# A change to a kernel

A Trainium2 kernel in Tile. Each change is traced through the code before it is run; then its result is given, and at the end why.

## The inputs

From the reference program:

~~~python
D_MODEL = 1024
BATCH = 1
SEQ = 512
DEPTH = 2
N_MIXERS = 2
GRID_W = 64
NA_HEADS = 16
NA_HEAD_DIM = D_MODEL // NA_HEADS
NA_WIN_ROWS = 8
NA_WIN_COLS = 16
FN_GROUPS = 8
FN_GROUP_DIM = D_MODEL // FN_GROUPS
D_FF = ((8 * D_MODEL // 3 + 127) // 128) * 128
CONV_W = 3
LN_EPS = 1e-5
ALPHA = (2.0 * DEPTH) ** 0.25
BETA = (8.0 * DEPTH) ** -0.25
N_NA_LAYERS = (DEPTH + 1) // 2
N_FN_LAYERS = DEPTH // 2
kernel_name = "hybrid_natten_fnet_convffn_deepnorm_adaln"
_drawn_inputs = setup_inputs
def setup_inputs(seed: int = 0) -> dict:
    key = jax.random.key(seed)
    ks = jax.random.split(key, 20)
    D, F = D_MODEL, D_FF
    nrm = lambda k, shape, s: jax.random.normal(k, shape, jnp.float32) * s
    x = nrm(ks[0], (BATCH, SEQ, D), 1.0)
    c = nrm(ks[1], (BATCH, D), 1.0)
    ada_w = nrm(ks[2], (DEPTH, D, 6 * D), 0.1 * D ** -0.5)
    ada_b = nrm(ks[3], (DEPTH, 6 * D), 0.01)
    w_qk = nrm(ks[4], (N_NA_LAYERS, D, 2 * D), D ** -0.5)
    w_v = nrm(ks[5], (N_NA_LAYERS, D, D), BETA * D ** -0.5)
    na_w_qkv = jnp.concatenate([w_qk, w_v], axis=-1)
    na_rpb = nrm(ks[6], (N_NA_LAYERS, NA_HEADS, 2 * NA_WIN_ROWS - 1, 2 * NA_WIN_COLS - 1), 0.02)
    na_w_o = nrm(ks[7], (N_NA_LAYERS, D, D), BETA * D ** -0.5)
    fn_w_o = nrm(ks[8], (N_FN_LAYERS, D, D), BETA * D ** -0.5)
    ln1_g = 1.0 + nrm(ks[9], (DEPTH, D), 0.01)
    ln1_b = nrm(ks[10], (DEPTH, D), 0.01)
    ffn_w_up = nrm(ks[11], (DEPTH, D, 2 * F), BETA * D ** -0.5)
    ffn_conv_w = nrm(ks[12], (DEPTH, CONV_W, F), CONV_W ** -0.5)
    ffn_conv_b = nrm(ks[13], (DEPTH, F), 0.01)
    ffn_w_down = nrm(ks[14], (DEPTH, F, D), BETA * F ** -0.5)
    ln2_g = 1.0 + nrm(ks[15], (DEPTH, D), 0.01)
    ln2_b = nrm(ks[16], (DEPTH, D), 0.01)
    return {"x": x, "c": c, "ada_w": ada_w, "ada_b": ada_b,
            "na_w_qkv": na_w_qkv, "na_rpb": na_rpb, "na_w_o": na_w_o, "fn_w_o": fn_w_o,
            "ln1_g": ln1_g, "ln1_b": ln1_b,
            "ffn_w_up": ffn_w_up, "ffn_conv_w": ffn_conv_w, "ffn_conv_b": ffn_conv_b, "ffn_w_down": ffn_w_down,
            "ln2_g": ln2_g, "ln2_b": ln2_b}
def setup_inputs(seed=0):
    import zlib
    import numpy as np
    out = dict(_drawn_inputs(seed))
    spreads = {}
    factors = {'ada_b': 8.0,
     'na_rpb': 64.0,
     'ln1_g': 41.861,
     'ln1_b': 43.613,
     'ffn_conv_b': 32.971,
     'ln2_g': 49.964,
     'ln2_b': 53.336}
    for name, (base, spread) in spreads.items():
        noise = np.random.default_rng([zlib.crc32(name.encode()), seed]).standard_normal(out[name].shape)
        drawn = base * np.exp(spread * noise) if base else spread * noise
        out[name] = __import__('jax').numpy.asarray(drawn.astype(out[name].dtype))
    for name, factor in factors.items():
        out[name] = (out[name] * factor).astype(out[name].dtype)
    return out
~~~

## The kernel

This version passes the check below.

~~~python
import math
from contextlib import ExitStack
import concourse.bass as bass
import concourse.tile as tile
from concourse import mybir
from concourse.bass import AP
from concourse.masks import make_identity
from concourse._compat import with_exitstack
F32 = mybir.dt.float32
F32R = mybir.dt.float32r
AF = mybir.ActivationFunctionType
ALU = mybir.AluOpType
P = 128
D = 1024
KT = D // P
S = 512
ST = S // P
F = 2816
FT = F // P
HEADS = 16
PAIRS = HEADS // 2
HD = 64
GROUPS = 8
DEPTH = 2
ALPHA = (2.0 * DEPTH) ** 0.25
LN_EPS = 1e-5
GELU_C = 0.044715
RPB_W = 32
RPB_H = 15 * RPB_W
RPB_PAD = 32
NBIAS = 264
COL_C = 0
COL_ADAB = 8
COL_LNG = COL_ADAB + DEPTH * 6 * KT
COL_LNB = COL_LNG + DEPTH * 2 * KT
COL_CW = COL_LNB + DEPTH * 2 * KT
COL_CB = COL_CW + DEPTH * 3 * FT
NCOLS = COL_CB + DEPTH * FT
ROW_GATE = 0
ROW_LNG = 4
ROW_LNB = 8
@with_exitstack
def tile_hybrid_encoder(ctx: ExitStack, tc: tile.TileContext, xT, x, cols_d, rows_d, ada0, ada_w, wqk0, wqk, wv,
                        wo, fnwo, up, down, rpb, mask_d, cas_seq, cas_ch, out):
    nc = tc.nc
    V, A, G, T = nc.vector, nc.scalar, nc.gpsimd, nc.tensor
    const = ctx.enter_context(tc.tile_pool(name="const", bufs=1))
    big = ctx.enter_context(tc.tile_pool(name="big", bufs=31))
    wraw = ctx.enter_context(tc.tile_pool(name="wraw", bufs=4))
    wsp = ctx.enter_context(tc.tile_pool(name="wsp", bufs=4))
    tmp = ctx.enter_context(tc.tile_pool(name="tmp", bufs=5))
    sml = ctx.enter_context(tc.tile_pool(name="sml", bufs=6))
    psum = ctx.enter_context(tc.tile_pool(name="psum", bufs=8, space=bass.MemoryType.PSUM))
    def bigt(shape, dtype, name):
        return big.tile(shape, dtype, tag="big", name=name)
    def bank(name, aux=False):
        if aux:
            return psum.tile([P, 512], F32, tag="aux", name=name, bufs=2)
        return psum.tile([P, 512], F32, tag="bank", name=name, bufs=6)
    def after(ins):
        return tc.issue_after(ins.ins)
    def f32(ap):
        return ap.bitcast(F32)
    def mm(o, lhsT, rhs, start, stop):
        return T.matmul(o, lhsT=lhsT, rhs=rhs, start=start, stop=stop)
    def mm3(o, lh, ll, rh, rl, start, stop):
        mm(o, lh, rh, start, False)
        mm(o, lh, rl, False, False)
        return mm(o, ll, rh, False, stop)
    cols = const.tile([P, NCOLS], F32, name="cols")
    nc.sync.dma_start(out=cols, in_=cols_d)
    ident = const.tile([P, P], F32, name="ident")
    make_identity(nc, ident)
    ones_r = const.tile([P, P], F32R, name="ones_r")
    G.memset(f32(ones_r), 1.0)
    mhalf = const.tile([P, 1], F32, name="mhalf")
    G.memset(mhalf, -0.5)
    def adab(l, v):
        o = COL_ADAB + (l * 6 + v) * KT
        return cols[:, o : o + KT]
    def lncol(base, l, i):
        o = base + (l * 2 + i) * KT
        return cols[:, o : o + KT]
    cs = const.tile([P, KT], F32, name="cs")
    ccol = cols[:, COL_C : COL_C + KT]
    A.activation(out=cs, in_=ccol, func=AF.Exp, scale=-1.0)
    V.tensor_scalar(out=cs, in0=cs, scalar1=1.0, scalar2=None, op0=ALU.add)
    V.reciprocal(out=cs, in_=cs)
    V.tensor_tensor(out=cs, in0=cs, in1=ccol, op=ALU.mult)
    def ada_accumulate(l, v, result):
        acc = None
        for k in range(KT):
            raw = wraw.tile([P, D], F32, tag="raw", name=f"ada_{l}_{v}_{k}")
            nc.sync.dma_start(out=raw, in_=ada_w[l, k * P : (k + 1) * P, v * D : (v + 1) * D])
            if k == 0:
                acc = bigt([P, D], F32, f"acc_{l}_{v}")
                V.tensor_scalar(out=acc, in0=raw, scalar1=cs[:, 0:1], scalar2=None, op0=ALU.mult)
            else:
                V.scalar_tensor_tensor(out=acc, in0=raw, scalar=cs[:, k : k + 1], in1=acc, op0=ALU.mult,
                                       op1=ALU.add)
            if k == KT - 1:
                result[(l, v)] = acc
            yield
    def ada_row_sums(acc, name):
        res = []
        for h in range(2):
            a = acc[:, h * 512 : (h + 1) * 512]
            hi = tmp.tile([P, 512], F32R, tag="t", name=f"{name}_hi{h}")
            lo = tmp.tile([P, 512], F32R, tag="t", name=f"{name}_lo{h}")
            A.copy(out=hi, in_=a)
            V.tensor_tensor(out=lo, in0=a, in1=f32(hi), op=ALU.subtract)
            b = bank(f"{name}_{h}", aux=True)
            mm(b, ones_r, hi, True, False)
            mm(b, ones_r, lo, False, True)
            res.append(b)
        return res
    def ada_cols(accs, l, v, name):
        bs = ada_row_sums(accs[(l, v)], name)
        col = sml.tile([P, KT], F32, tag="adacol", name=f"{name}_col")
        for h in range(2):
            t = tmp.tile([P, 4, P], F32, tag="t", name=f"{name}_d{h}")
            V.tensor_tensor(out=t, in0=bs[h].rearrange("p (k q) -> p k q", q=P),
                            in1=ident.unsqueeze(1).to_broadcast([P, 4, P]), op=ALU.mult)
            V.tensor_reduce(out=col[:, 4 * h : 4 * h + 4], in_=t, axis=mybir.AxisListType.X, op=ALU.add)
        V.tensor_tensor(out=col, in0=col, in1=adab(l, v), op=ALU.add)
        return col
    def bcast_row(r, name):
        t = bigt([P, D], F32, name)
        nc.sync.dma_start(out=t, in_=rows_d[r : r + 1, :].to_broadcast([P, D]))
        return t
    def gate_row(accs, l, v, name):
        row = bcast_row(ROW_GATE + 2 * l + (0 if v == 2 else 1), f"{name}_row")
        bs = ada_row_sums(accs[(l, v)], name)
        for h in range(2):
            r = row[:, h * 512 : (h + 1) * 512]
            V.scalar_tensor_tensor(out=r, in0=bs[h], scalar=1.0, in1=r, op0=ALU.add, op1=ALU.add)
        return row
    def modulation(sh, sc, ln, name):
        m = const.tile([P, 2 * KT], F32, name=f"mod_{name}")
        sp, bp = m[:, :KT], m[:, KT:]
        V.tensor_scalar(out=sc, in0=sc, scalar1=1.0, scalar2=None, op0=ALU.add)
        V.tensor_tensor(out=sp, in0=sc, in1=lncol(COL_LNG, *ln), op=ALU.mult)
        V.tensor_tensor(out=bp, in0=sc, in1=lncol(COL_LNB, *ln), op=ALU.mult)
        V.tensor_tensor(out=bp, in0=bp, in1=sh, op=ALU.add)
        return m
    class Stream:
        def __init__(self):
            self.specs, self.raws, self.tiles = [], [], []
        def add(self, src, shape, tag="w", eng=None):
            self.specs.append((src, shape, tag, eng or V))
            return len(self.specs) - 1
        def load(self, upto):
            while len(self.raws) <= min(upto, len(self.specs) - 1):
                i = len(self.raws)
                raw = wraw.tile(self.specs[i][1], F32, tag="raw", name=f"raw{i}")
                nc.sync.dma_start(out=raw, in_=self.specs[i][0])
                self.raws.append(raw)
        def emit(self, upto):
            while len(self.tiles) <= min(upto, len(self.specs) - 1):
                i = len(self.tiles)
                _, shape, tag, eng = self.specs[i]
                self.load(i)
                raw = self.raws[i]
                if tag == "w":
                    hi = wsp.tile(shape, F32R, tag="hi", name=f"hi{i}")
                    lo = wsp.tile(shape, F32R, tag="lo", name=f"lo{i}")
                else:
                    hi = bigt(shape, F32R, f"hi{i}")
                    lo = bigt(shape, F32R, f"lo{i}")
                A.copy(out=hi, in_=raw)
                eng.tensor_tensor(out=lo, in0=raw, in1=f32(hi), op=ALU.subtract)
                self.tiles.append((hi, lo))
        def get(self, i):
            self.emit(i)
            t = self.tiles[i]
            return t
    W = Stream()
    AHEAD = 3
    X = [const.tile([P, D], F32, name=f"x{s}") for s in range(ST)]
    def statistics(s, banks, gate, scale=None):
        st = sml.tile([P, 2, 6], F32, tag="st", name="st")
        for h in range(2):
            c = slice(h * 512, (h + 1) * 512)
            xs = X[s][:, c]
            V.tensor_tensor(out=banks[h], in0=banks[h], in1=gate[:, c], op=ALU.mult)
            if scale is None:
                V.tensor_tensor(out=xs, in0=banks[h], in1=xs, op=ALU.add)
            else:
                V.scalar_tensor_tensor(out=xs, in0=xs, scalar=scale, in1=banks[h], op0=ALU.mult, op1=ALU.add)
            V.bn_stats(out=st[:, h, :], in_=xs)
        mv = sml.tile([P, 2], F32, tag="mv", name="mv")
        V.bn_aggr(out=mv, in_=st)
        ve = sml.tile([P, 1], F32, tag="ve", name="ve")
        V.tensor_scalar(out=ve, in0=mv[:, 1:2], scalar1=LN_EPS, scalar2=None, op0=ALU.add)
        y = sml.tile([P, 1], F32, tag="y", name="y")
        power = G.tensor_tensor(out=y, in0=ve, in1=mhalf, op=ALU.pow)
        q = sml.tile([P, 1], F32, tag="q", name="q")
        V.tensor_scalar(out=q, in0=y, scalar1=y, scalar2=ve, op0=ALU.mult, op1=ALU.mult)
        V.tensor_scalar(out=q, in0=q, scalar1=-0.5, scalar2=1.5, op0=ALU.mult, op1=ALU.add)
        V.tensor_tensor(out=y, in0=y, in1=q, op=ALU.mult)
        return mv, y, power
    def normalise(s, banks, gate, scale=None):
        mv, y, power = statistics(s, banks, gate, scale)
        last = V.tensor_scalar(out=X[s], in0=X[s], scalar1=mv[:, 0:1], scalar2=y, op0=ALU.subtract, op1=ALU.mult)
        return power, last
    def alpha_rows(l, i, name):
        g = bcast_row(ROW_LNG + 2 * l + i, f"{name}_g")
        b = bcast_row(ROW_LNB + 2 * l + i, f"{name}_b")
        A.mul(g, g, ALPHA)
        A.mul(b, b, ALPHA)
        return g, b
    def residual(s, rows):
        V.tensor_tensor(out=X[s], in0=X[s], in1=rows[0], op=ALU.mult)
        V.tensor_tensor(out=X[s], in0=X[s], in1=rows[1], op=ALU.add)
    def new_u(name):
        uh = [bigt([P, 2, S], F32R, f"{name}h{j}") for j in range(4)]
        ul = [bigt([P, 2, S], F32R, f"{name}l{j}") for j in range(4)]
        return uh, ul
    def transpose_tile(s, mod, u):
        uh, ul = u
        c = slice(s * P, (s + 1) * P)
        for h in range(2):
            b = bank("tr", aux=True)
            for j in range(4):
                k = 4 * h + j
                T.transpose(out=b[:, j * P : (j + 1) * P], in_=X[s][:, k * P : (k + 1) * P], identity=ident)
            t = tmp.tile([P, 4, P], F32, tag="t", name="ut")
            for j in range(4):
                k = 4 * h + j
                A.activation(out=t[:, j, :], in_=b[:, j * P : (j + 1) * P], func=AF.Identity,
                             scale=mod[:, k : k + 1], bias=mod[:, KT + k : KT + k + 1])
            for j2 in range(2):
                q = 2 * h + j2
                tv = t[:, 2 * j2 : 2 * j2 + 2, :]
                A.copy(out=uh[q][:, :, c], in_=tv)
                last = V.tensor_tensor(out=ul[q][:, :, c], in0=tv, in1=f32(uh[q][:, :, c]), op=ALU.subtract)
        return last
    iqk, iv0, iv1 = {}, [], []
    iqk0 = []
    for j in range(4):
        iqk0.append(W.add(wqk0[j], [P, 2, 384]))
        iv0.append(W.add(wv[0, j], [P, 2, 512]))
    iqk[1] = [None, W.add(wqk[PAIRS + 1], [P, KT, P])]
    iv1 = [W.add(wv[1, j], [P, 2, 512]) for j in range(4)]
    for p in range(2, PAIRS):
        iqk[p] = [W.add(wqk[p], [P, KT, P]), W.add(wqk[PAIRS + p], [P, KT, P])]
    iwo = [W.add(wo[k * P : (k + 1) * P, :], [P, D], tag="w" if k < 4 else "big") for k in range(KT)]
    iup, idn = {}, {}
    LAST = 8
    iup[0] = [[W.add(up[0, f, j], [P, KT, P]) for j in range(2)] for f in range(FT)]
    idn[0] = [W.add(down[0, f * P : (f + 1) * P, :], [P, D],
                    tag="big" if FT - LAST <= f < FT - LAST + 4 else "w") for f in range(FT)]
    ifn = [W.add(fnwo[k * P : (k + 1) * P, :], [P, D], tag="w" if k < 4 else "big") for k in range(KT)]
    iup[1] = [[W.add(up[1, f, j], [P, KT, P]) for j in range(2)] for f in range(FT)]
    idn[1] = [W.add(down[1, f * P : (f + 1) * P, :], [P, D],
                    tag="big" if FT - LAST <= f < FT - LAST + 4 else "w") for f in range(FT)]
    accs, gates = {}, {}
    u0 = new_u("u0")
    mod0 = const.tile([P, 2 * KT], F32, name="mod0")
    vb = [bank(f"v0_{kb}") for kb in range(4)]
    qb, kb_, qb1 = bank("q0"), bank("k0"), bank("q1", aux=True)
    xt = {}
    def load_chunk(k):
        raws = []
        n = 2 if k == 0 else 4
        for h in range(2):
            raw = bigt([P, 4, 256], F32, f"ada0_{k}_{h}")
            for i in range(0, 4, n):
                nc.sync.dma_start(out=raw[:, i : i + n, :], in_=ada0[k, :, 4 * h + i : 4 * h + i + n, :])
            raws.append(raw)
        if k % 2 == 0:
            xt[k // 2] = bigt([P, 2, S], F32, f"xt{k // 2}")
            if k > 0:
                nc.sync.dma_start(out=xt[k // 2], in_=xT[k // 2])
        if k == 0:
            nc.sync.dma_start(out=xt[0][:, 0, :], in_=xT[0, :, 0, :])
            W.load(iv0[0])
            nc.sync.dma_start(out=xt[0][:, 1, :], in_=xT[0, :, 1, :])
        elif k % 2 == 0:
            W.load(iv0[k // 2])
        return raws
    accq, redq, done = {}, {}, {}
    def cond_first():
        acc, red = tmp.tile([P, 256], F32, tag="t", name="acc00"), bank("red", aux=True)
        for i in range(KT):
            r = raws[0][i // 4][:, i % 4, :]
            if i < 4:
                for b in range(2):
                    mm(red[:, b : b + 1], r[:, b * P : (b + 1) * P], cs[:, i : i + 1], i == 0 and b == 0, False)
            elif i == 4:
                V.tensor_scalar(out=acc, in0=r, scalar1=cs[:, i : i + 1], scalar2=None, op0=ALU.mult)
            else:
                V.scalar_tensor_tensor(out=acc, in0=r, scalar=cs[:, i : i + 1], in1=acc, op0=ALU.mult, op1=ALU.add)
        for b in range(2):
            mm(red[:, b : b + 1], acc[:, b * P : (b + 1) * P], f32(ones_r[:, 0:1]), False, b == 1)
        redq[0] = red
    def cond_accumulate(k):
        pair = tmp.tile([P, 2, 256], F32, tag="t", name="acc0")
        for i in range(KT):
            r, o = raws[k][i // 4][:, i % 4, :], pair[:, i % 2, :]
            if i < 2 and k == 1:
                V.tensor_scalar(out=o, in0=r, scalar1=cs[:, i : i + 1], scalar2=None, op0=ALU.mult)
            elif i < 2:
                A.mul(o, r, cs[:, i : i + 1])
            else:
                V.scalar_tensor_tensor(out=o, in0=r, scalar=cs[:, i : i + 1], in1=o, op0=ALU.mult, op1=ALU.add)
        accq[k] = pair
    def cond_reduce(k):
        pair, red = accq.pop(k), bank("red", aux=True)
        for b in range(2):
            for j in range(2):
                mm(red[:, b : b + 1], pair[:, j, b * P : (b + 1) * P], f32(ones_r[:, 0:1]), j == 0, j == 1)
        redq[k] = red
    def cond_finish(k):
        red = redq.pop(k)
        V.tensor_tensor(out=mod0[:, KT + k : KT + k + 1], in0=red[:, 0:1], in1=adab(0, 0)[:, k : k + 1], op=ALU.add)
        done["mod"] = V.scalar_tensor_tensor(out=mod0[:, k : k + 1], in0=red[:, 1:2], scalar=1.0,
                                             in1=adab(0, 1)[:, k : k + 1], op0=ALU.add, op1=ALU.add)
        x_ = xt[k // 2][:, k % 2, :]
        uh, ul = u0[0][k // 2][:, k % 2, :], u0[1][k // 2][:, k % 2, :]
        scale, bias = mod0[:, k : k + 1], mod0[:, KT + k : KT + k + 1]
        if k == 0:
            t = tmp.tile([P, S], F32, tag="t", name="u00")
            done["act"] = A.activation(out=uh, in_=x_, func=AF.Identity, scale=scale, bias=bias)
            V.tensor_scalar(out=t, in0=x_, scalar1=scale, scalar2=bias, op0=ALU.mult, op1=ALU.add)
            x_ = t
        else:
            A.activation(out=x_, in_=x_, func=AF.Identity, scale=scale, bias=bias)
            done["act"] = A.copy(out=uh, in_=x_)
        return V.tensor_tensor(out=ul, in0=x_, in1=f32(uh), op=ALU.subtract)
    def first_qk(k):
        uh, ul = u0[0][k // 2][:, k % 2, :], u0[1][k // 2][:, k % 2, :]
        wh, wl = (t[:, k % 2, :] for t in W.get(iqk0[k // 2]))
        for n, (w, u) in enumerate(((wh, uh), (wh, ul), (wl, uh))):
            for m, (b, step) in enumerate(((qb, -1), (kb_, 1), (qb1, -1))):
                mm(b, w[:, m * P : (m + 1) * P], u[:, ::step], k == 0 and n == 0, k == KT - 1 and n == 2)
    def first_v(k):
        uh, ul = u0[0][k // 2][:, k % 2, :], u0[1][k // 2][:, k % 2, :]
        vh, vl = W.get(iv0[k // 2])
        for n, (u, w) in enumerate(((uh, vh), (ul, vh), (uh, vl))):
            for kb in range(4):
                mm(vb[kb], u[:, kb * P : (kb + 1) * P], w[:, k % 2, :], k == 0 and n == 0, k == KT - 1 and n == 2)
    raws = [load_chunk(k) for k in range(3)]
    cond_first()
    W.emit(iqk0[0])
    with after(cond_finish(0)):
        cond_accumulate(1)
    with after(done["act"]):
        W.emit(iv0[0])
    for k in range(KT):
        if k + 3 < KT:
            raws.append(load_chunk(k + 3))
        first_qk(k)
        if k + 1 < KT:
            cond_reduce(k + 1)
            cond_finish(k + 1)
        if k % 2 == 0 and k + 2 < KT:
            with after(done["act"]):
                W.emit(iv0[k // 2 + 1])
        if k + 2 < KT:
            with after(done["mod"]):
                cond_accumulate(k + 2)
        first_v(k)
    mask = bigt([P, 2, 256], F32, "mask")
    nc.sync.dma_start(out=mask, in_=mask_d)
    PT = []
    for i in range(2):
        PT.append((bigt([P, 1024], F32R, f"pth{i}"), bigt([P, 1024], F32R, f"ptl{i}")))
    Vt = {}
    QK = {}
    ao = {}
    def evict_split(hi, lo, b, scale=None):
        if scale is None:
            done["act"] = A.copy(out=hi, in_=b)
            done["dve"] = V.tensor_tensor(out=lo, in0=b, in1=f32(hi), op=ALU.subtract)
        else:
            A.mul(hi, b, scale)
            V.scalar_tensor_tensor(out=lo, in0=b, scalar=scale, in1=f32(hi), op0=ALU.mult, op1=ALU.subtract)
    def evict_v(c, banks):
        for kb in range(4):
            t = bigt([P, 1024], F32R, f"v{c}_{kb}")
            t4 = t.rearrange("p (a b c) -> p a b c", b=4, c=64)
            evict_split(t4[:, :, 0:4:3, :], t4[:, :, 1:3, :], banks[kb].rearrange("p (a b c) -> p a b c", b=2, c=64))
            Vt[(c, kb)] = t
    def evict_q(p, qbank):
        q = bigt([P, 2, S], F32R, f"q{p}")
        ends = qbank.rearrange("p (a c) -> p a c", c=64)[:, 0:8:7, :]
        q2 = q.rearrange("p t (a c) -> p t a c", c=64)
        parts = [(q[:, t, 0:384], q2[:, t, 6:8, :]) for t in range(2)]
        for hi, b in zip(parts[0], (qbank[:, 64:448], ends)):
            A.mul(hi, b, HD ** -0.5)
        for hi, lo, b in zip(*parts, (qbank[:, 64:448], ends)):
            V.scalar_tensor_tensor(out=lo, in0=b, scalar=HD ** -0.5, in1=f32(hi), op0=ALU.mult, op1=ALU.subtract)
        return q
    def evict_k(p, kbank):
        k = bigt([P, 2, S], F32R, f"k{p}")
        evict_split(k[:, 0, :], k[:, 1, :], kbank)
        return k
    def proj_qk(p):
        res = []
        for ip in range(2):
            if iqk[p][ip] is None:
                res.append(qb1)
                continue
            b = bank(f"qk{p}_{ip}", aux=True)
            wh, wl = W.get(iqk[p][ip])
            for k in range(KT):
                step = -1 if ip == 0 else 1
                uh, ul = u0[0][k // 2][:, k % 2, ::step], u0[1][k // 2][:, k % 2, ::step]
                mm3(b, wh[:, k, :], wl[:, k, :], uh, ul, k == 0, k == KT - 1)
            res.append(b)
        return res
    def proj_v1():
        banks = [bank(f"v1_{kb}") for kb in range(4)]
        for j in range(4):
            vh, vl = W.get(iv1[j])
            for i in range(2):
                uh, ul = u0[0][j][:, i, :], u0[1][j][:, i, :]
                k = 2 * j + i
                for kb in range(4):
                    c = slice(kb * P, (kb + 1) * P)
                    mm3(banks[kb], uh[:, c], ul[:, c], vh[:, i, :], vl[:, i, :], k == 0, k == KT - 1)
        evict_v(1, banks)
    def qcols(j):
        return lambda t, h, r: t[r, h, (3 - j) * P : (4 - j) * P]
    def kcols(j):
        if j == 0:
            return lambda t, h, r: t[r, h, :].rearrange("p (a c) -> p a c", c=P)[:, 0:4:3, :]
        return lambda t, h, r: t[r, h, (j - 1) * P : (j + 1) * P]
    def make_bias(head):
        bx = tmp.tile([P, NBIAS], F32, tag="bx", name=f"bx{head}", bufs=2)
        for a in range(2):
            off = RPB_PAD + head * RPB_H + 8 * a - 8
            src = AP(tensor=rpb.tensor, offset=rpb.offset + off, ap=[[RPB_W, 8], [1, 8], [1, NBIAS]])
            nc.sync.dma_start(out=bx[64 * a : 64 * a + 64, :], in_=src)
        bm = tmp.tile([P, 2, 256], F32, tag="t", name=f"bm{head}")
        G.tensor_tensor(out=bm[:, 1, :].rearrange("p (m k c) -> p m k c", m=4, c=8),
                        in0=bx[:, 0:256].rearrange("p (k m c) -> p m k c", m=4, c=8),
                        in1=mask[:, 1, :].rearrange("p (m k c) -> p m k c", m=4, c=8), op=ALU.add)
        for h in range(2):
            G.tensor_tensor(out=bm[:, 0, h * P : (h + 1) * P].rearrange("p (m k c) -> p m k c", m=2, c=8),
                            in0=bx[:, 8:264].rearrange("p (k m c) -> p m k c", m=4, c=8)[:, 0:2],
                            in1=mask[:, 0, h * P : (h + 1) * P].rearrange("p (m k c) -> p m k c", m=2, c=8),
                            op=ALU.add)
        return bm
    probs = {}
    def scores(p):
        q, k = QK[p]
        rows = (slice(0, 64), slice(64, P))
        res = []
        for half in range(2):
            b = [bank(f"s{2 * p + hh}_{half}") for hh in range(2)]
            for jj in range(2):
                j = 2 * half + jj
                qc, kc = qcols(j), kcols(j)
                for n, (x, y) in enumerate(((0, 0), (0, 1), (1, 0))):
                    for hh, r in enumerate(rows):
                        mm(b[hh][:, jj * 256 : (jj + 1) * 256], qc(q, x, r), kc(k, y, r), n == 0, n == 2)
            res.append(b)
        return res
    def maxima(p, banks, bm):
        pt = [bigt([P, 4, 256], F32, f"p{2 * p + hh}") for hh in range(2)]
        mx, nmx = ([sml.tile([P, 4], F32, tag=n, name=n) for _ in range(2)] for n in ("mx", "nmx"))
        for half in range(2):
            for hh in range(2):
                for jj in range(2):
                    j = 2 * half + jj
                    V.tensor_tensor_reduce(out=pt[hh][:, j, :], in0=banks[half][hh][:, jj * 256 : (jj + 1) * 256],
                                           in1=bm[hh][:, min(j, 1), :], op0=ALU.add, op1=ALU.max, scale=1.0,
                                           scalar=-3.0e38, accum_out=mx[hh][:, j : j + 1])
        for hh in range(2):
            V.tensor_scalar(out=nmx[hh], in0=mx[hh], scalar1=-1.0, scalar2=None, op0=ALU.mult)
        return pt, nmx
    def softmax(p, hh, pt, nmx):
        rs = sml.tile([P, 4], F32, tag="rs", name="rs")
        for j in range(4):
            A.activation(out=pt[:, j, :], in_=pt[:, j, :], func=AF.Exp, scale=1.0, bias=nmx[:, j : j + 1],
                         accum_out=rs[:, j : j + 1])
        rec = V.reciprocal(out=rs, in_=rs)
        for j in range(4):
            norm = G.tensor_scalar(out=pt[:, j, :], in0=pt[:, j, :], scalar1=rs[:, j : j + 1], scalar2=0.0,
                                   op0=ALU.mult, op1=ALU.add)
        probs[2 * p + hh] = pt
        return rec, norm
    OUT_AT = {0: (0, 64, 256), 1: (64, 256, 512), 2: (192, 512, 768), 3: (320, 768, 960)}
    def transpose_probs(p):
        for hh in range(2):
            head = 2 * p + hh
            pt = probs.pop(head)
            ph, pl = PT[hh]
            b0, b1 = bank(f"pt{head}_0"), bank(f"pt{head}_1")
            for o, j, f in ((b0[:, 128:256], 0, 0), (b0[:, 64:192], 1, 0),
                            (b0[:, 256:384], 2, 0), (b0[:, 384:512], 1, 128),
                            (b1[:, 256:384], 0, 128), (b1[:, 320:448], 3, 128),
                            (b1[:, 0:128], 3, 0), (b1[:, 128:256], 2, 128)):
                T.transpose(out=o, in_=pt[:, j, f : f + P], identity=ident)
            evict_split(ph[:, 64:512], pl[:, 64:512], b0[:, 64:512])
            evict_split(ph[:, 512:960], pl[:, 512:960], b1[:, 0:448])
    def weigh_values(p):
        res = []
        for hh in range(2):
            b = bank(f"av{p}_{hh}")
            h = (2 * p + hh) % 8
            for n, kb in enumerate((0, 3, 1, 2)):
                v = Vt[(p // 4, kb)][:, h * P : (h + 1) * P]
                o, a, e = OUT_AT[kb]
                for m, z in enumerate(PT[hh]):
                    T.matmul(b[:, o : o + e - a], lhsT=v, rhs=z[:, a:e][:, ::-1], start=n == 0 and m == 0,
                             stop=n == 3 and m == 1, skip_group_check=True)
            res.append(b)
        return res
    def evict_values(p, banks):
        t = bigt([P, 2, S], F32R, f"ao{p}")
        for hh, b in enumerate(banks):
            r, r_lo = slice(64 * hh, 64 * hh + 64), slice(64 - 64 * hh, P - 64 * hh)
            bv = b.rearrange("p (h r c) -> p r h c", h=8, c=8)
            tv = t.rearrange("p t (r h c) -> p t r h c", h=8, c=8)
            d = tmp.tile([P, 8, 8, 8], F32, tag="t", name="avd")
            A.copy(out=tv[r, 0], in_=bv[r])
            V.tensor_tensor(out=d[r], in0=bv[r], in1=f32(tv[r, 0]), op=ALU.subtract)
            done["dve"] = V.tensor_tensor(out=tv[r, 1], in0=bv[r_lo], in1=d[r], op=ALU.add)
        ao[p] = t
    ada_list = [(0, 2), (0, 4), (0, 3), (0, 5), (1, 1), (1, 0), (1, 2), (1, 4), (1, 3), (1, 5)]
    def ada_iter():
        for l, v in ada_list:
            yield from ada_accumulate(l, v, accs)
    ada = ada_iter()
    def ada_step(n):
        for _ in range(n):
            next(ada, None)
    QK[0] = evict_q(0, qb), evict_k(0, kb_)
    evict_v(0, vb)
    bm = [make_bias(h) for h in range(2)]
    pt, nmx = maxima(0, scores(0), bm)
    q = evict_q(1, qb1)
    softmax(0, 0, pt[0], nmx[0])
    rec, norm = softmax(0, 1, pt[1], nmx[1])
    QK[1] = q, evict_k(1, proj_qk(1)[1])
    W.emit(iv1[3])
    with after(rec):
        ada_step(12)
    W.emit(iqk[2][1])
    for s in range(ST):
        nc.sync.dma_start(out=X[s], in_=x[s * P : (s + 1) * P, :])
    in_order = ExitStack()
    for i in range(PAIRS - 1):
        if i == 1:
            in_order.enter_context(tc.manual_schedule(engines={mybir.EngineType.DVE, mybir.EngineType.Activation,
                                                               mybir.EngineType.PE, mybir.EngineType.Pool}))
        if i == 0:
            proj_v1()
        else:
            qbank, kbank = proj_qk(i + 1)
            QK[i + 1] = evict_q(i + 1, qbank), evict_k(i + 1, kbank)
        if i == 0:
            gates[(0, 2)] = gate_row(accs, 0, 2, "g1_0")
        transpose_probs(i)
        if i + 2 == PAIRS:
            W.emit(iwo[3])
        bm = [make_bias(h) for h in (2 * i + 2, 2 * i + 3)]
        sbanks = scores(i + 1)
        vbanks = weigh_values(i)
        pt, nmx = maxima(i + 1, sbanks, bm)
        evict_values(i, vbanks)
        softmax(i + 1, 0, pt[0], nmx[0])
        ahead = iqk[i + 3] if i + 3 < PAIRS else iwo[0:2] if i + 3 == PAIRS else [None, None]
        if ahead[0] is not None:
            W.emit(ahead[0])
        ada_step(i > 0)
        rec, norm = softmax(i + 1, 1, pt[1], nmx[1])
        if ahead[1] is not None:
            W.emit(ahead[1])
        ada_step(i > 0)
    in_order.close()
    ob = {}
    def wo_part(s, ks, st, sp):
        if st:
            ob[s] = [bank(f"wo{s}_{h}", aux=s == 0) for h in range(2)]
        c = slice(s * P, (s + 1) * P)
        for h in range(2):
            hs = slice(h * 512, (h + 1) * 512)
            for n, k in enumerate(ks):
                wh, wl = W.get(iwo[k])
                mm3(ob[s][h], ao[k][:, 0, c], ao[k][:, 1, c], wh[:, hs], wl[:, hs], st and n == 0,
                    sp and n == len(ks) - 1)
    def ffn(l, u, rows_in, finish, steps):
        uh, ul = u[0]
        hs = []
        def products(f, bs, half, js=(0, 1)):
            c = slice(0, S) if half is None else slice(256 * half, 256 * half + 256)
            for j in js:
                wh, wl = W.get(iup[l][f][j])
                for k in range(KT):
                    mm3(bs[j][:, c], wh[:, k, :], wl[:, k, :], uh[k // 2][:, k % 2, c], ul[k // 2][:, k % 2, c],
                        k == 0, k == KT - 1)
        def activate(f, bs):
            a, g = bs
            cw = [cols[:, COL_CW + (l * 3 + j) * FT + f :][:, 0:1] for j in range(3)]
            cb = cols[:, COL_CB + l * FT + f :][:, 0:1]
            t = tmp.tile([P, S], F32, tag="t", name="conv")
            A.activation(out=t, in_=a, func=AF.Identity, scale=cw[1], bias=cb)
            V.scalar_tensor_tensor(out=t[:, 1:], in0=a[:, : S - 1], scalar=cw[0], in1=t[:, 1:], op0=ALU.mult,
                                   op1=ALU.add)
            V.scalar_tensor_tensor(out=t[:, : S - 1], in0=a[:, 1:], scalar=cw[2], in1=t[:, : S - 1], op0=ALU.mult,
                                   op1=ALU.add)
            q = tmp.tile([P, S], F32, tag="t", name="gel")
            A.activation(out=q, in_=t, func=AF.Square)
            V.scalar_tensor_tensor(out=q, in0=q, scalar=1.0 / GELU_C, in1=t, op0=ALU.add, op1=ALU.mult)
            A.activation(out=q, in_=q, func=AF.Tanh, scale=GELU_C * math.sqrt(2.0 / math.pi))
            V.scalar_tensor_tensor(out=t, in0=q, scalar=1.0, in1=t, op0=ALU.add, op1=ALU.mult)
            V.scalar_tensor_tensor(out=t, in0=t, scalar=0.5, in1=g, op0=ALU.mult, op1=ALU.mult)
            h = bigt([P, 2, S], F32R, f"h{l}_{f}")
            A.copy(out=h[:, 0, :], in_=t)
            ins = V.tensor_tensor(out=h[:, 1, :], in0=t, in1=f32(h[:, 0, :]), op=ALU.subtract)
            hs.append(h)
            return ins
        mod = u[1]
        finish(0)
        finish(1)
        transpose_tile(0, mod, u[0])
        finish(2)
        transpose_tile(1, mod, u[0])
        power, last = finish(3)
        W.emit(iup[l][1][1])
        pre = [[bank(f"up{f}_{j}") for j in range(2)] for f in range(2)]
        products(0, pre[0], 0, (0, 1))
        transpose_tile(2, mod, u[0])
        products(1, pre[1], 0, (0,))
        split = transpose_tile(3, mod, u[0])
        products(1, pre[1], 0, (1,))
        for f in range(FT):
            if f < 2:
                bs = pre[f]
                products(f, bs, 1)
            else:
                bs = [bank(f"up{f}_{j}") for j in range(2)]
                products(f, bs, None)
            W.emit(iup[l][f][1] + AHEAD if f < FT - 2 else iup[l][FT - 1][1])
            with after(split):
                if 3 <= f < 3 + ST:
                    residual(f - 3, rows_in)
                steps(f)
            split = activate(f, bs)
        return hs
    def down_proj(l, hs, order, steps, finish):
        bs = {s: [bank(f"dn{s}_{h}", aux=s == order[0]) for h in range(2)] for s in order}
        n0 = FT - LAST
        for f in range(n0):
            W.emit(idn[l][f] + AHEAD)
            wh, wl = W.get(idn[l][f])
            for s in order:
                c = slice(s * P, (s + 1) * P)
                for h in range(2):
                    cs_ = slice(h * 512, (h + 1) * 512)
                    mm3(bs[s][h], hs[f][:, 0, c], hs[f][:, 1, c], wh[:, cs_], wl[:, cs_], f == 0, False)
            steps(f)
        W.emit(idn[l][FT - 1])
        for s in order:
            c = slice(s * P, (s + 1) * P)
            for h in range(2):
                cs_ = slice(h * 512, (h + 1) * 512)
                for f in range(n0, FT):
                    wh, wl = W.get(idn[l][f])
                    mm3(bs[s][h], hs[f][:, 0, c], hs[f][:, 1, c], wh[:, cs_], wl[:, cs_], False, f == FT - 1)
            finish(s, bs[s])
    W.emit(iwo[5])
    wo_part(0, range(4), True, False)
    wo_part(1, range(4), True, False)
    transpose_probs(PAIRS - 1)
    wo_part(2, range(4), True, False)
    evict_values(PAIRS - 1, weigh_values(PAIRS - 1))
    with after(norm):
        W.emit(iwo[KT - 1])
    m1 = modulation(ada_cols(accs, 0, 3, "sh2_0"), ada_cols(accs, 0, 4, "sc2_0"), (0, 0), "ffn0")
    wo_part(3, range(4), True, False)
    W.emit(iup[0][0][1])
    rows = alpha_rows(0, 0, "ln1_0")
    def finish_wo(s):
        wo_part(s, range(4, KT), False, True)
        return normalise(s, ob[s], gates[(0, 2)], ALPHA)
    fst = {}
    def steps_up0(f):
        if 2 < f < 19:
            ada_step(2)
        if f == 8:
            gates[(0, 5)] = gate_row(accs, 0, 5, "g2_0")
        if f == 12:
            fst["sc"] = ada_cols(accs, 1, 1, "sc1_1")
        if f == FT - 1:
            W.emit(idn[0][0] + 1)
        if f == 16:
            m = modulation(ada_cols(accs, 1, 0, "sh1_1"), fst["sc"], (0, 1), "fn")
            fst["mod"] = m
            fst["scale"] = const.tile([P, KT], F32, name="sp_f")
            V.tensor_scalar(out=fst["scale"], in0=m[:, :KT], scalar1=1.0 / S, scalar2=None, op0=ALU.mult)
    hs = ffn(0, (new_u("u1"), m1), rows, finish_wo, steps_up0)
    mod_f, sp_f = fst["mod"], fst["scale"]
    eo = {}
    def split_const(src, shape, name):
        raw = wraw.tile(shape, F32, tag="raw", name=f"{name}_raw")
        nc.sync.dma_start(out=raw, in_=src)
        hi = bigt(shape, F32R, f"{name}_h")
        lo = bigt(shape, F32R, f"{name}_l")
        A.copy(out=hi, in_=raw)
        V.tensor_tensor(out=lo, in0=raw, in1=f32(hi), op=ALU.subtract)
        return hi, lo
    def steps_dn0(f):
        if f < 8:
            ada_step(2)
        if f == 1:
            gates[(1, 2)] = gate_row(accs, 1, 2, "g1_1")
        if f == 4:
            fst["sc"] = ada_cols(accs, 1, 4, "sc2_1")
        if f == 8:
            fst["m3"] = modulation(ada_cols(accs, 1, 3, "sh2_1"), fst["sc"], (1, 0), "ffn1")
        if f == 8:
            fst["seq"] = split_const(cas_seq, [P, 2, 2, 256], "cseq")
            fst["ch"] = split_const(cas_ch, [P, 2, P], "cch")
        if f == 10:
            fst["rows"] = alpha_rows(0, 1, "ln2_0")
    def butterfly(s, banks):
        normalise(s, banks, gates[(0, 5)])
        if s < 2:
            return
        t = s - 2
        for sign in range(2):
            eo[(sign, t)] = (bigt([P, D], F32R, f"eo{sign}{t}h"), bigt([P, D], F32R, f"eo{sign}{t}l"))
        for h in range(2):
            c = slice(h * 512, (h + 1) * 512)
            for sign, op in ((0, ALU.add), (1, ALU.subtract)):
                hi, lo = eo[(sign, t)]
                w = tmp.tile([P, 512], F32, tag="t", name="bf")
                ins = V.tensor_tensor(out=w, in0=X[t][:, c], in1=X[t + 2][:, c], op=op)
                A.copy(out=hi[:, c], in_=w)
                V.tensor_tensor(out=lo[:, c], in0=w, in1=f32(hi[:, c]), op=ALU.subtract)
        fst["last"] = ins
    down_proj(0, hs, (0, 2, 1, 3), steps_dn0, butterfly)
    sq, ch = fst["seq"], fst["ch"]
    hb = {}
    def seq_part(g, t):
        if t == 0:
            hb[g] = bank(f"fs{g}", aux=g >= 6)
        for par in range(2):
            e = eo[(par, t)]
            c = slice(g * P, (g + 1) * P)
            mm3(hb[g][:, par * 256 : par * 256 + 256], e[0][:, c], e[1][:, c], sq[0][:, t, par, :], sq[1][:, t, par, :],
                t == 0 and par == 0, t == 1 and par == 1)
    yt = {}
    hq = {}
    def channel_input(g):
        hh = bigt([P, 514], F32R, f"fh{g}")
        hl = bigt([P, 514], F32R, f"fl{g}")
        b = hb.pop(g)
        sc = sp_f[:, g : g + 1]
        t0 = sml.tile([P, 1], F32, tag="t0", name="t0")
        V.tensor_scalar(out=t0, in0=b[:, 0:1], scalar1=sc, scalar2=mod_f[:, KT + g : KT + g + 1], op0=ALU.mult,
                        op1=ALU.add)
        src = b.rearrange("p (two k) -> p two k", two=2)
        halves = [AP(tensor=z.tensor, offset=z.offset, ap=[z.ap[0], [258, 2], [1, 256]]) for z in (hh, hl)]
        first = [AP(tensor=z.tensor, offset=z.offset, ap=[z.ap[0], [256, 2]]) for z in (hh, hl)]
        A.mul(halves[0], src, sc)
        V.scalar_tensor_tensor(out=halves[1], in0=src, scalar=sc, in1=f32(halves[0]), op0=ALU.mult, op1=ALU.subtract)
        ins = A.copy(out=first[0], in_=t0.to_broadcast([P, 2]))
        V.tensor_tensor(out=first[1], in0=t0.to_broadcast([P, 2]), in1=f32(first[0]), op=ALU.subtract)
        rev = [AP(tensor=z.tensor, offset=z.offset + 256, ap=[z.ap[0], [257, 2], [-1, 256]]) for z in (hh, hl)]
        hq[g] = halves, rev
        return ins
    def channel_part(g):
        fwd, rev = hq.pop(g)
        yb = bank(f"fy{g}")
        mm3(yb, ch[0][:, 0, :], ch[1][:, 0, :], fwd[0], fwd[1], True, False)
        mm3(yb, ch[0][:, 1, :], ch[1][:, 1, :], rev[0], rev[1], False, True)
        y = bigt([P, 2, S], F32R, f"y{g}")
        src = yb.rearrange("p (two i) -> p i two", two=2)
        evict_split(y[:, 0, :].rearrange("p (i two) -> p i two", two=2),
                    y[:, 1, :].rearrange("p (i two) -> p i two", two=2), src)
        yt[g] = y
    m3 = fst["m3"]
    for t in range(2):
        for g in range(GROUPS):
            seq_part(g, t)
    for g in range(4):
        ins = channel_input(g)
    for g in range(GROUPS):
        if g + 4 < GROUPS:
            ins = channel_input(g + 4)
        if g < 4:
            with after(fst["last"]), after(ins):
                W.emit(ifn[g])
        channel_part(g)
    with after(fst["last"]), after(done["dve"]):
        for s in range(ST):
            residual(s, fst["rows"])
    rows = alpha_rows(1, 0, "ln1_1")
    fb = {}
    def fn_part(s, ks, st, sp):
        if st:
            fb[s] = [bank(f"fo{s}_{h}", aux=s == 0) for h in range(2)]
        c = slice(s * P, (s + 1) * P)
        for h in range(2):
            hs = slice(h * 512, (h + 1) * 512)
            for n, k in enumerate(ks):
                wh, wl = W.get(ifn[k])
                mm3(fb[s][h], yt[k][:, 0, c], yt[k][:, 1, c], wh[:, hs], wl[:, hs], st and n == 0,
                    sp and n == len(ks) - 1)
    for s in range(ST):
        fn_part(s, range(4), True, False)
        if s == 1:
            W.emit(ifn[KT - 1])
    W.emit(iup[1][0][1])
    def finish_fn(s):
        fn_part(s, range(4, KT), False, True)
        return normalise(s, fb[s], gates[(1, 2)])
    def steps_up1(f):
        if f > 2:
            ada_step(1)
        if f == 14:
            gates[(1, 5)] = gate_row(accs, 1, 5, "g2_1")
        if f == FT - 1:
            W.emit(idn[1][0] + 1)
    hs = ffn(1, (new_u("u3"), m3), rows, finish_fn, steps_up1)
    def steps_dn1(f):
        if f == 10:
            fst["og"] = bcast_row(ROW_LNG + 3, "og")
            fst["ob"] = bcast_row(ROW_LNB + 3, "ob")
    def finish_out(s, banks):
        mv, y, _ = statistics(s, banks, gates[(1, 5)])
        for h in range(2):
            c = slice(h * 512, (h + 1) * 512)
            V.scalar_tensor_tensor(out=X[s][:, c], in0=X[s][:, c], scalar=mv[:, 0:1], in1=fst["og"][:, c],
                                   op0=ALU.subtract, op1=ALU.mult)
        for h in range(2):
            c = slice(h * 512, (h + 1) * 512)
            V.scalar_tensor_tensor(out=X[s][:, c], in0=X[s][:, c], scalar=y, in1=fst["ob"][:, c], op0=ALU.mult,
                                   op1=ALU.add)
            nc.sync.dma_start(out=out[s * P : (s + 1) * P, c], in_=X[s][:, c])
    down_proj(1, hs, (0, 1, 2, 3), steps_dn1, finish_out)
def _layouts(inputs):
    import numpy as np
    f = {k: np.asarray(v) for k, v in inputs.items()}
    def colv(v):
        return np.ascontiguousarray(v.reshape(-1, P).T)
    r = {}
    x = f["x"][0]
    xh = x.reshape(8, 8, 8, D).transpose(1, 0, 2, 3).reshape(S, D)
    r["xT"] = np.ascontiguousarray(xh.T.reshape(4, 2, P, S).transpose(0, 2, 1, 3))
    r["x"] = x
    parts = [colv(f["c"][0])]
    for l in range(DEPTH):
        parts += [colv(f["ada_b"][l])]
    for n in ("g", "b"):
        for l in range(DEPTH):
            parts += [colv(f["ln1_" + n][l]), colv(f["ln2_" + n][l])]
    for l in range(DEPTH):
        parts += [colv(f["ffn_conv_w"][l, j]) for j in range(3)]
    for l in range(DEPTH):
        parts += [colv(f["ffn_conv_b"][l])]
    r["cols"] = np.ascontiguousarray(np.concatenate(parts, axis=1))
    ab = f["ada_b"].reshape(DEPTH, 6, D)
    r["rows"] = np.ascontiguousarray(np.stack(
        [ab[l, v] for l in range(DEPTH) for v in (2, 5)]
        + [f[f"ln{i}_g"][l] for l in range(DEPTH) for i in (1, 2)]
        + [f[f"ln{i}_b"][l] for l in range(DEPTH) for i in (1, 2)]))
    a0 = f["ada_w"][0].reshape(KT, P, 6, KT, P)[:, :, 0:2]
    r["ada0"] = np.ascontiguousarray(a0.transpose(3, 1, 0, 2, 4).reshape(KT, P, KT, 2 * P))
    r["ada_w"] = f["ada_w"]
    wq = f["na_w_qkv"][0]
    r["wqk"] = np.ascontiguousarray(wq[:, : 2 * D].reshape(KT, P, 2 * PAIRS, P).transpose(2, 1, 0, 3))
    r["wqk0"] = np.ascontiguousarray(
        wq[:, : 2 * D].reshape(4, 2, P, 2 * PAIRS, P)[:, :, :, [0, PAIRS, 1]].transpose(0, 2, 1, 3, 4)
        .reshape(4, P, 2, 3 * P))
    r["wv"] = np.ascontiguousarray(wq[:, 2 * D :].reshape(4, 2, P, 2, 512).transpose(3, 0, 2, 1, 4))
    r["wo"] = f["na_w_o"][0]
    r["fnwo"] = f["fn_w_o"][0]
    r["up"] = np.ascontiguousarray(f["ffn_w_up"].reshape(DEPTH, KT, P, 2, FT, P).transpose(0, 4, 3, 2, 1, 5))
    r["down"] = f["ffn_w_down"]
    rp = np.zeros((RPB_PAD + HEADS * RPB_H + 2 * RPB_PAD,), f["na_rpb"].dtype)
    rp[RPB_PAD : RPB_PAD + HEADS * RPB_H].reshape(HEADS, 15, RPB_W)[:, :, :31] = f["na_rpb"][0]
    r["rpb"] = rp
    neg = np.float32(-1.0e30)
    a, qc = np.arange(P) // 64, np.arange(P) % 8
    fm, fc = np.arange(256) // 64, np.arange(256) % 8
    rel = (8 * fm + fc - 23)[None, :] + (8 * a + qc)[:, None]
    mask = np.zeros((P, 2, 256), np.float32)
    mask[:, 1, :] = np.where((rel >= -8) & (rel < 8), np.float32(0), neg)
    mask[:, 0, :] = np.where((np.arange(256) // P)[None, :] != a[:, None], np.float32(0), neg)
    r["mask"] = mask
    s = np.arange(256)
    kk = np.arange(256)
    def cas(num, den):
        t = 2.0 * np.pi * (num % den) / den
        return np.cos(t) + np.sin(t)
    cseq = np.stack([cas(np.outer(s, 2 * kk + par), S) for par in range(2)])
    r["cas_seq"] = np.ascontiguousarray(cseq.reshape(2, 2, P, 256).transpose(2, 1, 0, 3)).astype(np.float32)
    m = np.arange(P)
    r["cas_ch"] = np.ascontiguousarray(np.stack([cas(-np.outer(m, m), P), cas(np.outer(m, m), P)], axis=1)).astype(np.float32)
    return r
_INS = ["xT", "x", "cols", "rows", "ada0", "ada_w", "wqk0", "wqk", "wv", "wo", "fnwo", "up", "down", "rpb", "mask",
        "cas_seq", "cas_ch"]
def kernel(**inputs):
    import concourse.bacc as _bacc
    import concourse.tile as _tile
    from concourse.bass_utils import run_bass_kernel_spmd as _run
    lay = _layouts(inputs)
    nc = _bacc.Bacc("TRN2", target_bir_lowering=False, num_devices=1)
    arrays, args = {}, []
    for name in _INS:
        a = lay[name]
        arrays[f"in_{name}_dram"] = a
        args.append(nc.dram_tensor(f"in_{name}_dram", a.shape, mybir.dt.from_np(a.dtype), kind="ExternalInput").ap())
    o = nc.dram_tensor("out_0_dram", (S, D), F32, kind="ExternalOutput").ap()
    with _tile.TileContext(nc) as tc:
        tile_hybrid_encoder(tc, *args, o)
    r = _run(nc, [arrays], core_ids=[0])
    return r.results[0]["out_0_dram"].reshape(1, S, D)
~~~

## The check

Each version is built for the chip and then run in the instruction-level simulator with its race detector on. The run must end, and the outputs must be finite and agree with the reference within bounds. A version can fail by a data race, a semaphore race, a deadlock, NaN or inf, wrong values, a read of memory that it has not written, or a refusal by the build. The simulator fills memory that was never written with NaN and refuses most reads of bytes that still belong to an earlier tile. Tile gives a tile its slot at its first write; tiles of one tag take their slots in the order in which the code first writes them, while other ready work may be reordered; a deadlock over slots is found when the kernel is built. The race detector takes semaphore waits and drains, with what follows from them, as order. Queue order serves between TensorE's matmuls and transposes, except in the row-tile case below; on another engine it does not order a compute instruction's write after an earlier compute instruction's read, whatever the distance. It also counts as data races, when nothing orders them, two engines on one PSUM bank and 32-partition quadrant, reads included; two matmuls from different row tiles of one tiling mode into one bank and quadrant; and two Pool instructions in which different Q7 cores both read or both write the same 16 partitions, the cores being counted from each operand's start partition. A wait on an engine's compute instruction covers its earlier compute instructions. Most reads of SBUF or PSUM bytes last written under another tensor's name are refused, padding included.

## Change 1, to the kernel above

~~~diff
--- before.py
+++ after.py
@@ -575,7 +575,7 @@
     ob = {}
     def wo_part(s, ks, st, sp):
         if st:
-            ob[s] = [bank(f"wo{s}_{h}", aux=s == 0) for h in range(2)]
+            ob[s] = [bank(f"wo{s}_{h}", aux=s == ST - 1) for h in range(2)]
         c = slice(s * P, (s + 1) * P)
         for h in range(2):
             hs = slice(h * 512, (h + 1) * 512)
@@ -664,14 +664,16 @@
                     mm3(bs[s][h], hs[f][:, 0, c], hs[f][:, 1, c], wh[:, cs_], wl[:, cs_], False, f == FT - 1)
             finish(s, bs[s])
     W.emit(iwo[5])
+    sc2 = ada_cols(accs, 0, 4, "sc2_0")
     wo_part(0, range(4), True, False)
     wo_part(1, range(4), True, False)
+    sh2 = ada_cols(accs, 0, 3, "sh2_0")
     transpose_probs(PAIRS - 1)
     wo_part(2, range(4), True, False)
     evict_values(PAIRS - 1, weigh_values(PAIRS - 1))
     with after(norm):
         W.emit(iwo[KT - 1])
-    m1 = modulation(ada_cols(accs, 0, 3, "sh2_0"), ada_cols(accs, 0, 4, "sc2_0"), (0, 0), "ffn0")
+    m1 = modulation(sh2, sc2, (0, 0), "ffn0")
     wo_part(3, range(4), True, False)
     W.emit(iup[0][0][1])
     rows = alpha_rows(0, 0, "ln1_0")
~~~

### Trace

1. Hunks in diff order.
   - `wo_part`: `aux=s == 0` becomes `aux=s == ST - 1`. `wo0_*` moves to PSUM tag "bank" (6 slots), and `wo3_*` moves to tag "aux" (2 slots).
   - `sc2 = ada_cols(accs, 0, 4, ...)` now precedes `wo_part(0, ...)`. It touches two "aux" banks, tag "t" in `tmp`, and tag "adacol".
   - `sh2 = ada_cols(accs, 0, 3, ...)` now sits between `wo_part(1, ...)` and `transpose_probs(PAIRS - 1)`, on the same tags.
   - `modulation(sh2, sc2, (0, 0), "ffn0")` takes the two columns by name.

2. Are `accs[(0, 4)]` and `accs[(0, 3)]` present at the earlier calls? `ada_list` begins (0,2), (0,4), (0,3), at 8 yields each. `ada_step(12)` runs before the loop. Inside it, `ada_step(i > 0)` runs twice for i = 1 to 6, which is 12 more. That makes 24 steps, and the 24th sets `result[(0, 3)]` at `k == KT - 1` before its yield. Both keys exist.

3. Are the argument order and the lifetimes kept? `modulation(sh, sc, ...)` receives `sh2, sc2`, matching the old order. "adacol" has 6 buffers and two are live. Each half of `ada_row_sums` writes `hi`/`lo` in "t" and finishes with them in its two matmuls. The products in `t` go straight into `tensor_reduce`, so nothing is held over.

4. Slots of "aux" (2). `sc2_0_0` and `sc2_0_1` take both and are released by the multiplies against `ident`. `sh2_0_0/1` follow, then `wo3_0/1`, held until `finish_wo(3)`. The next "aux" users are the `tr` banks of `transpose_tile(0, ...)`, first written after `wo3` in code order. Does `finish_wo(3)` depend on those `tr` banks? It runs `wo_part(3, range(4, KT), ...)` and `normalise`, which read `ao`, `iwo` weights, `gates[(0, 2)]` and `X[3]`. None of these comes from `transpose_tile`, so "aux" makes no cycle by itself.

5. Slots of "bank" (6), in code order after the loop. The older `s*`, `pt*` and `av*` tiles are released by `maxima`, `evict_split` and `evict_values`.
   - `wo0_0, wo0_1`: 2 held.
   - `wo1_0, wo1_1`: 4 held.
   - `pt14_0, pt14_1`: 6 held, back to 4 after the two `evict_split` calls of head 14.
   - `pt15_0, pt15_1`: 6 held, back to 4 likewise.
   - `wo2_0, wo2_1`: 6 held.
   - `av7_0, av7_1` from `weigh_values(PAIRS - 1)`: these need two slots with none free.

6. Can any `wo` bank be released before `av7` is written? The first half is `wo_part(s, range(4), True, False)`, which leaves the groups open. The banks are next touched by `wo_part(s, range(4, KT), False, True)` and then read by `statistics`, both inside `finish_wo`. Release comes after that last read. With KT = 8, the second half runs k = 4, 5, 6, 7 and reads `ao[7][:, 0, c]` and `ao[7][:, 1, c]`.

7. Who writes `ao[7]`? The loop `for i in range(PAIRS - 1)` calls `evict_values(i, vbanks)` for i = 0 to 6. Only `evict_values(PAIRS - 1, weigh_values(PAIRS - 1))` sets `ao[7]`, and its data comes from `av7_0` and `av7_1`. So `av7` waits for a slot of `wo0`, `wo1` or `wo2`; each of those waits for matmuls on `ao[7]`; and `ao[7]` waits for `av7`. The cycle is closed.

8. Could the scheduler avoid it by reordering? `in_order.close()` has ended the manual schedule, so ready work may move. First writes within one tag still follow the code, and `wo2` precedes `av7` in "bank". The "aux" tag cannot lend a slot, since it has its own two buffers. In the earlier version `wo0` sat in "aux", so `wo1` and `wo2` held 4 of 6 and `av7` took the last two.

9. Weighing. The new operands are legal and the columns are the same values. PSUM still has 8 banks of 2 KiB per partition, the limit the Trainium skill gives, so space is not refused. The slot cycle of steps 5 to 7 depends on no timing, and it is met when slots are allocated, before any simulated instruction runs. The forecast is a deadlock over "bank" slots at `av7_0`, found when the kernel is built.

Verdict before the run: it deadlocks (chance of passing: 3 in 100).

### Result

The version deadlocked.

~~~text
DeadlockException: Deadlock detected!
Tile av7_0_2442 (needed by I-2443, InstMatmult from kernel.py::508) is waiting for a slot of tag 'bank' of pool 'psum' (bufs=6); all of that tag's slots are held by wo0_0_2314, wo0_1_2315, wo1_0_2340, wo1_1_2341, wo2_0_2416, wo2_1_2417.
Tile hi37_2980 (needed by I-2982, InstTensorCopy from kernel.py::170) is waiting for a slot of tag 'hi' of pool 'wsp' (bufs=4); all of that tag's slots are held by hi33_2514, hi34_2520, hi35_2764, hi36_2770.
Tile raw39_3051 (needed by I-3052, InstDMACopy from kernel.py::156) is waiting for a slot of tag 'raw' of pool 'wraw' (bufs=4); all of that tag's slots are held by raw31_2469, raw32_2475, raw37_2978, raw38_3045.
If the tiles on a line above must be live at the same time, raise bufs= for their tag or give some of them another tag.
  line 914, in kernel: with _tile.TileContext(nc) as tc:
~~~

## Trying a fix

Steps 5 to 7 already found this: `av7_0` needs a "bank" slot while `wo0_0` to `wo2_1` hold all 6 and wait for `ao[7]`. The repair must leave two slots for `av7`; opening `wo2` after `evict_values` does so and keeps both early `ada_cols` calls.

~~~diff
--- before.py
+++ after.py
@@ -670,6 +670,6 @@
     sh2 = ada_cols(accs, 0, 3, "sh2_0")
     transpose_probs(PAIRS - 1)
+    evict_values(PAIRS - 1, weigh_values(PAIRS - 1))
     wo_part(2, range(4), True, False)
-    evict_values(PAIRS - 1, weigh_values(PAIRS - 1))
     with after(norm):
         W.emit(iwo[KT - 1])
~~~

`wo0` and `wo1` hold 4 of 6 "bank" slots, so the `pt` pairs and then `av7` pass through the other two, and `wo2` takes them after `evict_values`. The remaining risk is "aux": the `tr` banks of tile 0 wait for `wo3`, whose release in `finish_wo(3)` needs none of them. The "w" weights still wait only on `wo_part(3, ...)`. The sums are unchanged, so a pass is likely. Chance of passing: 88 in 100.

The patched version passed the check.

The run confirms that opening `wo2` after `evict_values` cures the fault, and that `wo3` in "aux" closes no cycle; nothing was run on a chip. Given up is `wo2`'s first half ahead of `av7`. "must leave two slots": one would do, since `evict_values` reads each bank alone, so holding back `wo2_1` is another place, untested. "wait only on `wo_part(3, ...)`": all four first halves read `iwo[0]` to `iwo[3]`.

## Why change 1 failed

The deciding rule is stated Tile behaviour: tiles of one tag are first written in code order, so `av7` cannot pass `wo2`. The cycle itself comes from the code. Before the change `aux=s == 0` protected these lines, by keeping one open pair out of "bank". The waits on `hi37` and `raw39` are likely downstream, since ffn weights cannot be used while `finish_wo` is blocked.

On a chip. The build stops while the instructions are being ordered, so no program exists and nothing reaches a chip.

The trace in hindsight. The forecast was right, and steps 5 to 7 decided it. Step 2's 24 accumulation steps also recount: 12 before the loop, 2 in each of i = 1 to 6. Step 5 overstates one point: `av7_0` and `av7_1` do not need two slots at once, since one free slot could serve them in turn; with none free the forecast stands. Step 4's question, whether `wo3` in "aux" closes a cycle, was left open by the first build, which stopped at the deadlock. The patched version keeps `wo3` there and passes, which bears step 4 out. The message's `hi37` and `raw39` waits went unforecast, and why `raw31` and `raw32` were still held is not shown.

To carry over. When a PSUM tile moves between tags, walk the receiving tag's first writes in code order, counting the slots held by accumulation groups still open. Where a later tile of that tag feeds the matmuls that close those groups, check that a slot is free for it, or comes free without those matmuls: in the patched version `av7` still feeds the matmuls that close `wo0` and `wo1`, and it passes because slots are left.
